# A change to a kernel

A Trainium2 kernel in raw Bass for eight cores. Each change is traced through the code before it is run; then its result is given, and at the end why.

## The inputs

From the reference program:

~~~python
D_MODEL = 1024
BATCH = 8
SEQ = 2048
DEPTH = 1
DEC_BATCH = 128
DEC_SEQ = 8
PAST_LEN = 16384
PAGE_SIZE = 128
D_A = D_MODEL
D_B = D_MODEL
K_A = 3
K_B = 31
PLE_DIM = 256
EPS = 1e-6
LN_EPS = 1e-5
SPLITS = [D_A, 2 * D_A, 3 * D_A, 4 * D_A,
          4 * D_A + D_B, 4 * D_A + 2 * D_B, 4 * D_A + 3 * D_B,
          4 * D_A + 3 * D_B + D_MODEL]
D_IN = 4 * D_A + 3 * D_B + 2 * D_MODEL
kernel_name = "hybrid_shortconv_conformer_conv_decoder_step"
def setup_inputs(seed: int = 0) -> dict:
    key = jax.random.key(seed)
    ks = jax.random.split(key, 24)
    f32 = jnp.float32
    def nrm(k, shape, scale):
        return jax.random.normal(k, shape, f32) * scale
    return {
        "x_prompt": nrm(ks[0], (BATCH, SEQ, D_MODEL), 1.0),
        "x_sample": nrm(ks[1], (DEC_BATCH, DEC_SEQ, D_MODEL), 1.0),
        "state_conv_a": nrm(ks[2], (DEPTH, DEC_BATCH, K_A - 1, D_A), 1.0),
        "state_conv_b": nrm(ks[3], (DEPTH, DEC_BATCH, K_B - 1, D_B), 0.5),
        "p_prompt": nrm(ks[4], (DEPTH, BATCH, SEQ, PLE_DIM), 1.0),
        "p_sample": nrm(ks[5], (DEPTH, DEC_BATCH, DEC_SEQ, PLE_DIM), 1.0),
        "g_mix": 1.0 + nrm(ks[6], (DEPTH, D_MODEL), 0.02),
        "w_in": nrm(ks[7], (DEPTH, D_MODEL, D_IN), D_MODEL ** -0.5),
        "w_conv_a": nrm(ks[8], (DEPTH, K_A, D_A), K_A ** -0.5),
        "w_out_a": nrm(ks[9], (DEPTH, D_A, D_MODEL), D_A ** -0.5),
        "w_conv_b": nrm(ks[10], (DEPTH, K_B, D_B), K_B ** -0.5),
        "b_conv_b": nrm(ks[11], (DEPTH, D_B), 0.02),
        "ln_g": 1.0 + nrm(ks[12], (DEPTH, D_B), 0.02),
        "ln_b": nrm(ks[13], (DEPTH, D_B), 0.02),
        "w_out_b": nrm(ks[14], (DEPTH, D_B, D_MODEL), D_B ** -0.5),
        "w_o": nrm(ks[15], (DEPTH, D_MODEL, D_MODEL), D_MODEL ** -0.5),
        "w_pe": nrm(ks[16], (DEPTH, PLE_DIM, D_MODEL), PLE_DIM ** -0.5),
        "g_ple": 1.0 + nrm(ks[17], (DEPTH, D_MODEL), 0.02),
        "w_pg": nrm(ks[18], (DEPTH, D_MODEL, D_MODEL), D_MODEL ** -0.5),
        "g_final": 1.0 + nrm(ks[19], (D_MODEL,), 0.02),
    }
~~~

## The kernel

This version passes the check below. Parts that the changes do not touch are left out, as marked.

~~~python
import contextlib
import numpy as np
import concourse.bass as bass
import concourse.mybir as mybir
from concourse.bass_utils import run_bass_kernel_spmd
F32 = mybir.dt.float32
BF16 = mybir.dt.bfloat16
AF = mybir.ActivationFunctionType
ALU = mybir.AluOpType
D = 1024
NCH = 8
EPS = 1e-6
LN_EPS = 1e-5
NTOK = 2176
NP = 1024
NS = 128
TM = NP + NS
NPH = 16
NCOL = 64
V_GMIX, V_GPLE, V_B2, V_LNG, V_LNB, V_WCA, V_MK = 0, 8, 16, 24, 32, 40, 64
NV = 66
BLOCKS = [
# ... lines 23 to 25 left out
W = 2 + NCOL
def token_rows():
    rows = []
    for b in BLOCKS:
        for ph in range(NPH):
            rows += [b["t0"] + NPH * i + ph for i in range(NCOL)]
    rows += list(range(2048, NTOK))
    return np.array(rows)
class Sched:
    def __init__(self, nc):
        self.nc = nc
        self.ops = []
        self.last_writer = {}
        self.readers = {}
        self.chan_count = {}
        self.alias = {}
    def add(self, eng, fn, reads=(), writes=(), dma=None):
        idx = len(self.ops)
        chan = eng if dma is None else ("dma", dma)
        writes = list(writes)
        over = writes + [a for w in writes for a in self.alias.get(w, [])]
        deps = set()
        for r in reads:
            w = self.last_writer.get(r)
            if w is not None:
                deps.add(w)
        for r in over:
            w = self.last_writer.get(r)
            if w is not None:
                deps.add(w)
            for rd in self.readers.get(r, {}).values():
                deps.add(rd)
        keep = set()
        for d in deps:
            o = self.ops[d]
            if o["chan"] == eng and dma is None:
                if eng == "pe":
                    continue
            keep.add(d)
        for r in reads:
            self.readers.setdefault(r, {})[chan] = idx
        for r in writes:
            self.last_writer[r] = idx
            self.readers[r] = {}
        seq = None
        if dma is not None:
            seq = self.chan_count.get(chan, 0) + 1
            self.chan_count[chan] = seq
        self.ops.append(dict(eng=eng, chan=chan, fn=fn, deps=keep, dma=dma, seq=seq,
                             signal=dma is not None))
        for d in keep:
            self.ops[d]["signal"] = True
        return idx
    def emit(self, final_wait_eng="sp"):
# ... lines 80 to 82 left out
        for o in ops:
            if o["dma"] is None and o["signal"]:
                cnt[o["chan"]] = cnt.get(o["chan"], 0) + 1
                o["seq"] = cnt[o["chan"]]
        chans = []
        for o in ops:
            if o["signal"] and o["chan"] not in chans:
                chans.append(o["chan"])
        with contextlib.ExitStack() as st:
            sems = {}
            for c in chans:
                nm = "s_" + (c if isinstance(c, str) else "d_" + str(c[1]))
                sems[c] = st.enter_context(nc.semaphore(nm))
            block = st.enter_context(nc.Block())
            final = {}
            for o in ops:
                if o["dma"] is not None:
                    final[o["chan"]] = o["seq"] * 16
            def run(engname, e):
                waited = {}
                for o in ops:
# ... lines 104 to 106 left out
                    for d in o["deps"]:
                        od = ops[d]
                        v = od["seq"] * (16 if od["dma"] is not None else 1)
                        if v > need.get(od["chan"], 0):
                            need[od["chan"]] = v
# ... lines 112 to 117 left out
                    if o["signal"]:
                        ins.then_inc(sems[o["chan"]], 16 if o["dma"] is not None else 1)
                if engname == final_wait_eng:
                    for c, v in final.items():
# ... lines 122 to 124 left out
            def _(e):
                run("pe", e)
            @block.scalar
            def _(e):
                run("act", e)
            @block.vector
            def _(e):
                run("dve", e)
            @block.gpsimd
            def _(e):
                run("pool", e)
            @block.sync
            def _(e):
                run("sp", e)
def build_program():
    nc = bass.Bass("TRN2", target_bir_lowering=False)
    def din(name, shape):
        return nc.dram_tensor(name, shape, F32, kind="ExternalInput").ap()
    def dout(name, shape):
        return nc.dram_tensor(name, shape, F32, kind="ExternalOutput").ap()
# ... lines 145 to 164 left out
    vd = [nc.dram_tensor(f"vd{i}", [NCH, NPH, 128, W], BF16).ap() for i, b in enumerate(BLOCKS)]
    vdn = nc.dram_tensor("vdn", [NCH, 8, 128, 16], BF16).ap()
    st_d = [nc.dram_tensor(f"st{i}", [2, NP + b["ns"]], F32).ap() for i, b in enumerate(BLOCKS)]
    with contextlib.ExitStack() as st:
        def sb(name, shape, dt):
            return st.enter_context(nc.sbuf_tensor("t_" + name, shape, dt))
        S = Sched(nc)
        places = {}
        class Region:
            def __init__(self, name, nbytes):
                self.name = name
                self.f = sb(name, [128, nbytes // 4], F32)
                self.b = self.f.bitcast(BF16)
                places[name] = []
            def at(self, lo, n, dt, res=(), group=None):
                size = 4 if dt == F32 else 2
                for r in res:
                    places[self.name].append((r, lo, lo + n * size, group or r))
                v = self.f if dt == F32 else self.b
                return v[:, lo // size:lo // size + n]
        def finish_alias():
            for lst in places.values():
                for r, lo, hi, g in lst:
                    S.alias.setdefault(r, [])
                    S.alias[r] += [r2 for r2, lo2, hi2, g2 in lst if lo < hi2 and lo2 < hi and g != g2]
        idb = sb("idb", [128, 128], BF16)
        onesq = sb("onesq", [128, 32], F32)
        vecs = sb("vecs", [128, NV], F32)
        mhalf = sb("mhalf", [128, 1], F32)
        halo_v = sb("halo_v", [128, NCH, NPH, 2], BF16)
        hista = sb("hista", [128, NCH, 32], F32)
        halo_s = sb("halo_s", [128, NCH, 2], F32)
        ssq = sb("ssq", [128, 64], F32)
        msq = sb("msq", [128, 64], F32)
        rsd = sb("rsd", [128, 64], F32)
        vkeep = [sb(f"vkeep{i}", [128, 160], F32) for i in range(2)]
        skeep = sb("skeep", [128, NCH, 34], F32)
        uT = sb("uT", [128, NCH, TM], BF16)
        NRING = 14
        ring = [sb(f"ring{i}", [128, D], BF16) for i in range(NRING)]
        YA = Region("ya", NCH * TM * 2)
        yaT = YA.b.rearrange("p (k n) -> p k n", k=NCH)
        for k in range(NCH):
            YA.at(k * TM * 2, TM, BF16, [f"ya{k}"])
        gfin = YA.at(0, D, F32, ["gfin"])
        gmixb = YA.at(4096, D, F32, ["gmixb"])
        pT = YA.at(8192, 2 * TM, BF16, ["pT"]).rearrange("p (q n) -> p q n", q=2)
        CB = Region("c", NCH * TM * 4)
        cbuf = CB.f.rearrange("p (k n) -> p k n", k=NCH)
        cbufb = CB.b.rearrange("p (k n) -> p k n", k=NCH)
        for k in range(NCH):
            o = k * TM * 4
            CB.at(o, TM, F32, [f"c{k}", f"c{k}s"], group=f"c{k}")
            CB.at(o, TM, BF16, [f"yb{k}"])
            CB.at(o + 2 * TM, TM, BF16, [f"m{k}"])
            CB.at(o, D, F32, [f"x{k}"])
        RB = NCOL * W * 2
        WR = Region("wr", 36864)
        R = [WR.at(RB * i, RB // 2, BF16, [f"R{i}_{s}" for s in range(3)], group=f"R{i}") for i in range(2)]
        o = 2 * RB
        RS = [WR.at(o + 2048 * i, D, BF16, [f"RS{i}h", f"RS{i}n"], group=f"RS{i}") for i in range(2)]
        o += 4096
        wcv = [WR.at(o + 4096 * i, 2 * D, BF16, [f"wcv{i}_0", f"wcv{i}_1"], group=f"wcv{i}") for i in range(2)]
        o += 8192
        wcs = [WR.at(o + 2048 * i, D, BF16, [f"wcs{i}"]) for i in range(2)]
        wo_t = [WR.at(2048 * k, D, BF16, [f"wo{k}"]) for k in range(NCH)]
        wpg_t = [WR.at(16384 + 2048 * k, D, BF16, [f"wpg{k}"]) for k in range(NCH)]
        wpe_t = [WR.at(32768 + 2048 * k, D, BF16, [f"wpe{k}"]) for k in range(2)]
        TA = Region("ta", 2 * TM * 4)
        tas = [TA.at(TM * 4 * i, TM, F32, [f"ta{i}"]) for i in range(2)]
        u2T = [TA.at(2048 * i, D, BF16, [f"u2T{i}"]).rearrange("p (k t) -> p k t", k=NCH) for i in range(2)]
        junk = TA.at(4096, D, BF16, ["junk"])
        NTMP = 6
        TP = Region("tmp", NTMP * TM * 4)
        tmp = [TP.at(TM * 4 * i, TM, F32, [f"tmp{i}"]) for i in range(NTMP)]
        Abuf = [TP.at(TM * 4 * i, D, F32, [f"A{i}"]) for i in range(2)]
        Bbuf = [TP.at(TM * 4 * (2 + i), D, F32, [f"B{i}_0", f"B{i}_1"], group=f"B{i}") for i in range(2)]
        ybuf = [TP.at(TM * 4 * (4 + i), D, F32, [f"yt{i}_0", f"yt{i}_1"], group=f"yt{i}") for i in range(2)]
        SX = 128 + NP + 32 + NS
        VB = NPH * W * 2
        XV = Region("xv", max(2 * SX * 4 + 2 * VB + 512, 4 * 4096))
        sext = [XV.at(SX * 4 * i, SX, F32, [f"sext{i}{q}" for q in ("", "l", "h", "g", "n")], group=f"sext{i}")
                for i in range(2)]
        vt = [XV.at(2 * SX * 4 + VB * i, VB // 2, BF16, [f"vt{i}a", f"vt{i}b", f"vt{i}h"], group=f"vt{i}")
              for i in range(2)]
        vn = [XV.at(2 * SX * 4 + 2 * VB + 256 * i, 128, BF16, [f"vn{i}"]) for i in range(2)]
        NXS = 4
        xs = [XV.at(4096 * i, D, F32, [f"xs{i}"]) for i in range(NXS)]
        AC = Region("acc", 2 * TM * 4)
        accs = AC.at(0, TM, F32, ["accs"])
        accq = AC.at(TM * 4, TM, F32, ["accq"])
        xb = [AC.at(2048 * i, D, BF16, [f"xb{i}"]) for i in range(2)]
        xn = [AC.at(4096 + 2048 * i, D, BF16, [f"xn{i}"]) for i in range(2)]
        finish_alias()
        ps = st.enter_context(nc.psum_tensor("ps", [128, 8, 512], F32))
        psb = ps.bitcast(BF16)
        psf = ps.rearrange("p b n -> p (b n)")
        tfree_list = list(range(NTMP))
        def talloc():
            while not tfree_list:
                assert pend or act_pend
                drain(0.01)
                if not tfree_list:
                    act_flush()
            k = tfree_list.pop(0)
            return tmp[k], f"tmp{k}"
        def tfree(r):
            tfree_list.append(int(r[3:]))
        WL = []
        def wcol(c0, j):
            return w_in[c0 * NCH + j, :, :]
        def plan_weights():
            def glu(j):
                return [wcol(5, j), wcol(4, j)]
            def s3w(j):
                return [wcol(2, j), wcol(1, j), wcol(3, j), wcol(0, j)]
            def s5a(j):
                return [wcol(7, j), w_oa[j, :, :]]
            def s5b(j):
                return [wcol(8, j), w_ob[j, :, :]]
# ... lines 285 to 299 left out
        def pump(maxn=4, after=()):
            n = 0
            while n < maxn and wst["nl"] < len(WL) and wst["nl"] - NRING < wst["nd"]:
                n += 1
                t = wst["nl"]
                wst["nl"] += 1
                k = t % NRING
                src = WL[t]
                S.add("pool", lambda e, k=k, src=src: e.dma_start(out=ring[k][:, :], in_=src),
                      reads=after, writes=[f"ring{k}"], dma=f"ring{k}")
        def wuse():
            t = wst["nu"]
            wst["nu"] += 1
            if t >= wst["nl"]:
                pump(NRING)
            assert t < wst["nl"]
            return t % NRING
        def wdone(n=1):
            wst["nd"] += n
            pump()
        stat_ctr = [0]
        def stat_col():
            c = stat_ctr[0] % 64
            stat_ctr[0] += 1
            return c
        def sq_sum(src_ap, src_res, n=D):
            c = stat_col()
            S.add("act", lambda e, c=c: e.activation(out=junk[:, 0:n], in_=src_ap, func=AF.Square,
                                                     accum_out=ssq[:, c:c + 1]),
                  reads=src_res, writes=["junk", f"ssq{c}"])
            return c
        def rs_of(cols, half=False):
            f = 4.0 if half else 1.0
            add, ares = f * EPS, []
            for c in cols:
                S.add("pool", lambda e, c=c, add=add: e.tensor_scalar(
                    out=msq[:, c:c + 1], in0=ssq[:, c:c + 1], scalar1=f / D, scalar2=add,
                    op0=ALU.mult, op1=ALU.add),
                    reads=[f"ssq{c}"] + ares, writes=[f"msq{c}"])
                add, ares = msq[:, c:c + 1], [f"msq{c}"]
            S.add("pool", lambda e, c=c: e.tensor_tensor(out=rsd[:, c:c + 1], in0=msq[:, c:c + 1],
                                                         in1=mhalf[:, 0:1], op=ALU.pow),
                  reads=[f"msq{c}", "mhalf"], writes=[f"rsd{c}"])
            return rsd[:, c:c + 1], f"rsd{c}"
        def rms_stats(src_ap, src_res, half=False):
            return rs_of([sq_sum(src_ap, src_res)], half)
        def vcol(off, j=0):
            return vecs[:, off + j:off + j + 1]
        def tiles_of(b):
            blk = BLOCKS[b]
            return [blk["row0"] + 128 * i for i in range((NP + blk["ns"]) // 128)]
        def next_count(t, nt, nn_all, nn):
            if nn >= nn_all:
                return 0
            return 2 if t == 1 and nn_all - nn > nt - t else 1
        XU = []
        for b in range(len(BLOCKS)):
# ... lines 357 to 366 left out
        def xload(upto):
            while xst["nl"] < min(upto, len(XU)):
                u = xst["nl"]
                xst["nl"] += 1
                k = u % NXS
                S.add("sp", lambda e, k=k, r=XU[u]: e.dma_start(out=xs[k], in_=x_d[r:r + 128, :]),
                      writes=[f"xs{k}"], dma=f"xs{k}")
        def xuse(row0):
            u = xst["nu"]
            xst["nu"] += 1
            assert XU[u] == row0 and u < xst["nl"], (u, row0, xst["nl"])
            return u
        def xdone(u):
            xst["done"].add(u)
            while xst["nd"] in xst["done"]:
                xst["nd"] += 1
            xload(min(xst["nd"] + NXS, xst["cap"]))
        pend = []
        def bg(cost, fn):
            pend.append((cost, fn))
        def drain(budget=99.0):
            while pend and budget > 0:
                c, fn = pend.pop(0)
                budget -= c
                fn()
        act_pend = []
        def act_flush():
            while act_pend:
                act_pend.pop(0)()
        S.add("sp", lambda e: e.dma_start(out=cbuf[:, 0, 0:D], in_=x_d[0:128, :]), writes=["x0"], dma="x0")
        S.add("pool", lambda e: e.dma_start(out=idb[:], in_=ident_d), writes=["idb"], dma="idb")
        S.add("sp", lambda e: e.dma_start(out=vecs[:], in_=vecs_d), writes=["vecs"], dma="vecs")
        for i in range(1, 8):
# ... lines 400 to 405 left out
        S.add("dve", lambda e: e.tensor_scalar(out=vecs[:, V_B2:V_B2 + 8], in0=vecs[:, V_B2:V_B2 + 8], scalar1=2.0,
                                               scalar2=None, op0=ALU.mult), reads=["vecs"], writes=["vecs"])
        S.add("act", lambda e: e.activation(out=ssq[:, 63:64], in_=onesq[:, 0:1], func=AF.Square),
              reads=["onesq"], writes=["ssq63"])
        S.add("act", lambda e: e.activation(out=ssq[:, 63:64], in_=onesq[:, 0:1], func=AF.Tanh),
              reads=["onesq"], writes=["ssq63"])
        pump(2)
        RESIDENT = []
        def plan_resident():
            for nm, t, src, nk in (("wo", wo_t, w_o, NCH), ("wpg", wpg_t, w_pg, NCH), ("wpe", wpe_t, w_pe, 2)):
                for k in range(nk):
                    RESIDENT.append(lambda nm=nm, t=t, src=src, k=k: S.add("pool", lambda e: e.dma_start(
                        out=t[k], in_=src[128 * k:128 * k + 128, :]),
                        writes=[f"{nm}{k}"], dma=f"{nm}{k}"))
                    if nm == "wpg":
                        act_scale.append(k)
        act_scale = []
        def resident(n):
            for _ in range(n):
                if RESIDENT:
                    RESIDENT.pop(0)()
        def scale_wpg(n):
            for _ in range(n):
                if act_scale and len(RESIDENT) <= 9 - act_scale[0]:
                    k = act_scale.pop(0)
                    S.add("act", lambda e, k=k: e.activation(out=wpg_t[k], in_=wpg_t[k], func=AF.Copy,
                                                             scale=vcol(V_GPLE, k)),
                          reads=[f"wpg{k}", "vecs"], writes=[f"wpg{k}"])
        def do_block(bi, blk):
            ns = blk["ns"]
            T = NP + ns
            TQ = T // 4
            last = bi == len(BLOCKS) - 1
            tiles = tiles_of(bi)
            nt = len(tiles)
            nxt = tiles_of(bi + 1) if not last else []
            nslot = 3 if not ns else 2
            nb = 2 if not ns else 3
            slot_ctr = [0]
            chunks = [(0, 512), (512, 1024)] + ([(1024, T)] if ns else [])
            def salloc():
                b = (slot_ctr[0] % nslot) * nb
                slot_ctr[0] += 1
                return b
            def pres(b):
                return [f"ps{b + i}" for i in range(nb)]
            def pf(b, lo=0, hi=T):
                return psf[:, 512 * b + lo:512 * b + hi]
            def mm(b, k_, k, lo, hi, src, res):
                S.add("pe", lambda e: e.matmul(
                    psf[:, 512 * b + lo:512 * b + hi], lhsT=ring[k_][:, 128 * k:128 * k + 128],
                    rhs=src[:, k, lo:hi], start=(k == 0), stop=(k == NCH - 1), skip_group_check=True),
                    reads=[f"ring{k_}"] + res, writes=[f"ps{b + lo // 512}"])
            def ures(lo, hi):
                return [f"uT{t}" for t in range(lo // 128, (hi + 127) // 128)]
            def unit_u():
                b, k_ = salloc(), wuse()
                for lo, hi in chunks:
                    for k in range(NCH):
                        mm(b, k_, k, lo, hi, uT, ures(lo, hi))
                wdone()
                return b
            def unit_w(src, sres):
                b, k_ = salloc(), wuse()
                for k in range(NCH):
                    for lo, hi in chunks:
                        mm(b, k_, k, lo, hi, src, [f"{sres}{k}"])
                wdone()
                return b
            def pv(a):
                return a.rearrange("p (h n) -> p h n", h=NPH)
            def wcv_load(j):
                v = j % 2
                S.add("pool", lambda e: e.dma_start(out=wcs[v][0:96, :], in_=w_cv[j, :, :]),
                      writes=[f"wcs{v}"], dma=f"wcs{v}")
                if ns:
                    S.add("pool", lambda e: e.dma_start(out=RS[v][0:80, :], in_=sbh_d[j, :, :]),
                          writes=[f"RS{v}h"], dma=f"RS{v}h")
            def wcv_spread(j):
                v = j % 2
                for c in range(2):
                    S.add("act", lambda e, c=c: e.activation(
                        out=wcv[v][0:96, :].rearrange("p (m c) -> p m c", c=2)[:, :, c], in_=wcs[v][0:96, :],
                        func=AF.Copy, scale=vecs[0:96, V_MK + c:V_MK + c + 1]),
                        reads=[f"wcs{v}", "vecs"], writes=[f"wcv{v}_{c}"])
                if ns:
                    S.add("pool", lambda e: e.tensor_scalar(
                        out=RS[v][0:80, :], in0=RS[v][0:80, :], scalar1=2.0, scalar2=None, op0=ALU.mult),
                        reads=[f"RS{v}h"], writes=[f"RS{v}h"])
# ... lines 495 to 545 left out
            def glu_tanh(j, b):
                tgs[j] = talloc()
                tg, tgr = tgs[j]
                S.add("act", lambda e: e.activation(out=tg[:, 0:T], in_=pf(b), func=AF.Tanh, scale=0.5),
                      reads=pres(b), writes=[tgr])
            def glu(j, mid=None):
                b = unit_u()
                glu_tanh(j, b)
                act_flush()
                if mid is not None:
                    mid()
                bv = unit_u()
                glu_evac(j, b, bv)
                drain(4.6)
# ... lines 560 to 577 left out
                def t2():
                    S.add("dve", lambda e: e.transpose(out=cbuf[:, j, 0:NP], in_=Z[:, 0:NP]),
                          reads=[Zr], writes=[f"c{j}"])
                    tfree(Zr)
                    if not ns:
                        act_pend.append(lambda: stat_sq(j))
                bg(1.3, t2)
            def conv_s(j):
                v = j % 2
                rr = [f"RS{v}h", f"RS{v}n", f"wcv{v}_0", f"wcv{v}_1"]
                for r in range(16):
                    for q in range(4):
                        g = 16 * q + r
                        rhs = RS[v][0:96, 16 * g:16 * g + 16]
                        S.add("pe", lambda e, r=r, q=q, g=g, rhs=rhs: e.matmul(
                            psf[32 * q:32 * q + 32, 3072 + 32 * r:3072 + 32 * r + 32],
                            lhsT=wcv[v][0:96, 32 * g:32 * g + 32],
# ... lines 595 to 604 left out
                def cp_():
                    S.add("act", lambda e: e.copy(
                        out=cbuf[:, j, NP:T].rearrange("p (t q) -> p t q", t=8),
                        in_=Z[:, 512:768].rearrange("p (t q) -> p t q", t=8)[:, :, 0:16]),
                        reads=[Zr], writes=[f"c{j}s"])
                    tfree(Zr)
                    bg(0, lambda: act_pend.append(lambda: stat_sq(j)))
                act_pend.append(cp_)
            def cres(j):
                return [f"c{j}"] + ([f"c{j}s"] if ns else [])
            def stat_sq(j):
                if j == 0:
                    S.add("act", lambda e: e.activation(out=accq[:, 0:T], in_=cbuf[:, j, 0:T], func=AF.Square,
                                                        bias=vcol(V_B2, j)),
                          reads=cres(j) + ["vecs"], writes=["accq"])
                else:
                    tq, tqr = talloc()
                    S.add("act", lambda e: e.activation(out=tq[:, 0:T], in_=cbuf[:, j, 0:T], func=AF.Square,
                                                        bias=vcol(V_B2, j)),
                          reads=cres(j) + ["vecs"], writes=[tqr])
                def acc():
                    if j == 0:
                        S.add("dve", lambda e: e.tensor_scalar(out=accs[:, 0:T], in0=cbuf[:, 0, 0:T],
                                                               scalar1=vcol(V_B2, 0), scalar2=None, op0=ALU.add),
                              reads=cres(0) + ["vecs"], writes=["accs"])
                    else:
                        S.add("dve", lambda e: e.scalar_tensor_tensor(
                            out=accs[:, 0:T], in0=cbuf[:, j, 0:T], scalar=vcol(V_B2, j), in1=accs[:, 0:T],
                            op0=ALU.add, op1=ALU.add),
                            reads=cres(j) + ["accs", "vecs"], writes=["accs"])
                def accs2():
                    S.add("dve", lambda e: e.tensor_tensor(out=accq[:, 0:T], in0=accq[:, 0:T], in1=tq[:, 0:T],
                                                           op=ALU.add),
                          reads=[tqr, "accq"], writes=["accq"])
                    tfree(tqr)
# ... lines 640 to 642 left out
            def s3_chunk(j, mid=None, mid2=None):
                x_ = j % 2
                F = sext[x_]
                sres = f"sext{x_}"
                bh = unit_u()
                th, thr = talloc()
                S.add("act", lambda e: e.copy(out=th[:, 0:T], in_=pf(bh)), reads=pres(bh), writes=[thr])
                S.add("act", lambda e: e.copy(out=F[:, 0:128].rearrange("p (r n) -> p r n", r=2)[:, :, 0:1],
                                              in_=halo_s[:, j, :].unsqueeze(2)),
                      reads=[f"halo_s{j}"], writes=[sres + "h"])
                if ns:
                    S.add("act", lambda e: e.copy(out=F[:, 1152:1184], in_=hista[:, j, :]),
                          reads=["hista"], writes=[sres + "g"])
                wcv_spread(j)
                act_flush()
                if mid2 is not None:
                    mid2()
                bc = unit_u()
# ... lines 661 to 668 left out
                tail = F[:, 128 + 14 * 64:1152].rearrange("p (r n) -> p r n", r=2)
                if mid is not None:
                    mid()
                drain(5.0)
                bz = unit_u()
                tz, tzr = talloc()
                S.add("act", lambda e: e.activation(out=tz[:, 0:T], in_=pf(bz), func=AF.Silu),
                      reads=pres(bz), writes=[tzr])
                S.add("act", lambda e: e.copy(out=F[:, 0:128].rearrange("p (r n) -> p r n", r=2)[:, :, 1:64],
                                              in_=tail[:, :, 0:63]),
                      reads=[sres], writes=[sres + "l"])
                if not last:
                    S.add("act", lambda e: e.copy(out=halo_s[:, j, :].unsqueeze(2), in_=tail[:, :, 63:64]),
                          reads=[sres], writes=[f"halo_s{j}"])
                else:
                    S.add("act", lambda e: e.copy(out=skeep[:, j, 0:2].unsqueeze(2), in_=tail[:, :, 63:64]),
                          reads=[sres], writes=[f"skeep{j}"])
                    S.add("act", lambda e: e.copy(out=skeep[:, j, 2:34], in_=F[:, 1280:1312]),
                          reads=[sres + "n"], writes=[f"skeep{j}n"])
                act_flush()
                if mid is not None and ns:
                    conv_s(7)
                bb = unit_u()
# ... lines 692 to 696 left out
                def tap(k, lo, hi, base, step, rr):
                    t2, t2r = hold[0]
                    src = F[:, base + step * k:base + step * k + hi - lo]
                    if k == 0:
                        S.add("dve", lambda e: e.tensor_scalar(out=t2[:, lo:hi], in0=src, scalar1=wt[0], scalar2=None,
                                                               op0=ALU.mult), reads=rr, writes=[t2r])
                    else:
                        S.add("dve", lambda e: e.scalar_tensor_tensor(
                            out=t2[:, lo:hi], in0=src, scalar=wt[k], in1=t2[:, lo:hi], op0=ALU.mult, op1=ALU.add),
                            reads=rr + [t2r], writes=[t2r])
                def taps(k):
                    if not hold:
                        hold.append(talloc())
                    tap(k, 0, NP, 0, 64, rres)
                    if ns:
                        tap(k, NP, T, 1152, 16, [sres + "n", sres + "g", "vecs"])
                def prod():
                    t2, t2r = hold[0]
                    S.add("dve", lambda e: e.tensor_tensor(out=yaT[:, j, 0:T], in0=t2[:, 0:T], in1=tz[:, 0:T],
                                                           op=ALU.mult),
                          reads=[t2r, tzr], writes=[f"ya{j}"])
                    tfree(t2r)
                    tfree(tzr)
# ... lines 720 to 722 left out
            def ln_stats():
                for q in range(4):
                    for b, src, nm in ((6, accs, "accs"), (7, accq, "accq")):
                        S.add("pe", lambda e, b=b, q=q, src=src: e.matmul(
                            ps[32 * q:32 * q + 32, b, 0:TQ], lhsT=onesq[:], rhs=src[:, TQ * q:TQ * q + TQ],
                            start=True, stop=True, tile_position=(0, 32 * q), skip_group_check=True),
                            reads=["onesq", nm], writes=[f"ps{b}"])
                tm, tmr = talloc()
                mean, var = tm[:, 0:TQ], tm[:, 288:288 + TQ]
                rn = tm[:, 576:576 + 2 * TQ].rearrange("p (w n) -> p w n", w=2)
                S.add("dve", lambda e: e.tensor_copy(out=mean, in_=ps[:, 6, 0:TQ]), reads=["ps6"], writes=[tmr])
                S.add("dve", lambda e: e.tensor_tensor(out=var, in0=mean, in1=mean, op=ALU.mult),
                      reads=[tmr], writes=[tmr + "v"])
                S.add("dve", lambda e: e.scalar_tensor_tensor(out=var, in0=ps[:, 7, 0:TQ], scalar=4.0 * LN_EPS, in1=var,
                                                              op0=ALU.add, op1=ALU.subtract),
                      reads=["ps7", tmr + "v"], writes=[tmr + "v"])
                S.add("act", lambda e: e.activation(out=var, in_=var, func=AF.Ln),
                      reads=[tmr + "v"], writes=[tmr + "v"])
                S.add("act", lambda e: e.activation(out=rn[:, 0], in_=var, func=AF.Exp, scale=-0.5),
                      reads=[tmr + "v"], writes=[tmr + "r"])
                S.add("dve", lambda e: e.scalar_tensor_tensor(out=rn[:, 1], in0=mean, scalar=-1.0, in1=rn[:, 0],
# ... lines 744 to 752 left out
            def s4_chunk(j):
                bz = unit_u()
                tb, tbr = talloc()
                S.add("act", lambda e: e.activation(out=tb[:, 0:T], in_=pf(bz), func=AF.Silu),
                      reads=pres(bz), writes=[tbr])
                return tb, tbr
            def s4_norm(j):
                tx, txr = talloc()
                S.add("dve", lambda e: e.scalar_tensor_tensor(
                    out=tx[:, 0:T], in0=cbuf[:, j, 0:T], scalar=vcol(V_B2, j), in1=accs[:, 0:T],
                    op0=ALU.add, op1=ALU.mult),
                    reads=cres(j) + ["accs", "vecs"], writes=[txr])
                S.add("dve", lambda e: e.tensor_tensor(out=tx[:, 0:T], in0=tx[:, 0:T], in1=accq[:, 0:T], op=ALU.add),
                      reads=[txr, "accq"], writes=[txr])
                S.add("act", lambda e: e.activation(out=tx[:, 0:T], in_=tx[:, 0:T], func=AF.Silu,
                                                    scale=vcol(V_LNG, j), bias=vcol(V_LNB, j)),
                      reads=[txr, "vecs"], writes=[txr])
                return tx, txr
            def s4_prod(j, t, x):
                S.add("dve", lambda e: e.tensor_tensor(out=cbufb[:, j, 0:T], in0=x[0][:, 0:T], in1=t[0][:, 0:T],
                                                       op=ALU.mult),
                      reads=[x[1], t[1]], writes=[f"yb{j}"])
                tfree(t[1])
                tfree(x[1])
            def s5_gate():
                bg_ = unit_u()
                tg, tgr = talloc()
                S.add("act", lambda e: e.activation(out=tg[:, 0:T], in_=pf(bg_), func=AF.Tanh, scale=0.5),
                      reads=pres(bg_), writes=[tgr])
                return tg, tgr
            def s5_stt(b, tg, tgr, dst, dstr):
                S.add("dve", lambda e: e.scalar_tensor_tensor(out=dst[:, 0:T], in0=tg[:, 0:T], scalar=1.0, in1=pf(b),
                                                              op0=ALU.add, op1=ALU.mult),
                      reads=pres(b) + [tgr], writes=[dstr])
            def s5_a(j, mid=None):
                tg, tgr = s5_gate()
                if mid is not None:
                    mid()
                b = unit_w(yaT, "ya")
                s5_stt(b, tg, tgr, tas[j % 2], f"ta{j % 2}")
                tfree(tgr)
            def s5_b(j):
                tg, tgr = s5_gate()
                b = unit_w(cbufb, "yb")
                s5_stt(b, tg, tgr, tg, tgr)
                S.add("dve", lambda e: e.tensor_tensor(out=cbufb[:, j, TM:TM + T], in0=tas[j % 2][:, 0:T],
                                                       in1=tg[:, 0:T], op=ALU.add),
                      reads=[f"ta{j % 2}", tgr], writes=[f"m{j}"])
                tfree(tgr)
            pair_ctr = [3]
            def palloc():
                p = pair_ctr[0] % 4
                pair_ctr[0] += 1
                return 2 * p
            def pr2(b):
                return [f"ps{b}", f"ps{b + 1}"]
            s6 = {}
            def h2(a):
                return a.rearrange("p (h m) -> p h m", h=2)
            def A_mm(t):
                b = palloc()
                for k in range(NCH):
                    for h in range(2):
                        S.add("pe", lambda e, h=h, k=k: e.matmul(
                            ps[:, b + h, :], lhsT=cbufb[:, k, TM + 128 * t:TM + 128 * t + 128],
                            rhs=wo_t[k][:, 512 * h:512 * h + 512],
                            start=(k == 0), stop=(k == NCH - 1)),
                            reads=[f"m{k}", f"wo{k}"], writes=[f"ps{b + h}"])
                s6["A", t] = b
            def A_stt(t):
                sl, b = t % 2, s6["A", t]
                u = xuse(tiles[t])
                S.add("dve", lambda e: e.scalar_tensor_tensor(
                    out=h2(Abuf[sl]), in0=ps[:, b:b + 2, :], scalar=0.5, in1=h2(xs[u % NXS]),
                    op0=ALU.mult, op1=ALU.add),
                    reads=pr2(b) + [f"xs{u % NXS}"], writes=[f"A{sl}"])
                xdone(u)
            def A_xb(t):
                sl = t % 2
                S.add("act", lambda e: e.copy(out=xb[sl], in_=Abuf[sl]), reads=[f"A{sl}"], writes=[f"xb{sl}"])
            def A_turn_dma(t):
                sl = t % 2
                S.add("sp", lambda e: e.dma_start_transpose(out=u2T[sl], in_=xb[sl]),
                      reads=[f"xb{sl}"], writes=[f"u2T{sl}"], dma=f"u2T{sl}")
            def A_turn_pe(t):
                sl = t % 2
                b = palloc()
                for k in range(NCH):
                    S.add("pe", lambda e, k=k: e.transpose(out=psb[:, b, k * 128:(k + 1) * 128],
                                                           in_=xb[sl][:, k * 128:(k + 1) * 128], identity=idb[:]),
                          reads=[f"xb{sl}", "idb"], writes=pr2(b))
                S.add("dve", lambda e: e.tensor_copy(out=u2T[sl], in_=psb[:, b, :].rearrange("p (k t) -> p k t", t=128)),
                      reads=pr2(b), writes=[f"u2T{sl}"])
            def A_sq(t):
                sl = t % 2
                s6["r2", t] = rms_stats(Abuf[sl], [f"A{sl}"], half=True)
            def pe_mm(t):
                b = palloc()
                for q in range(2):
                    for h in range(2):
                        S.add("pe", lambda e, h=h, q=q: e.matmul(
                            ps[:, b + h, :], lhsT=pT[:, q, 128 * t:128 * t + 128],
                            rhs=wpe_t[q][:, 512 * h:512 * h + 512],
                            start=(q == 0), stop=(q == 1)),
                            reads=["pT", f"wpe{q}"], writes=[f"ps{b + h}"])
                s6["pe", t] = b
            def pg_mm(t, halves=False):
                sl = t % 2
                b = palloc()
                order = [(k, h) for h in range(2) for k in range(NCH)] if halves else \
                    [(k, h) for k in range(NCH) for h in range(2)]
                for k, h in order:
                    S.add("pe", lambda e, h=h, k=k: e.matmul(
                        ps[:, b + h, :], lhsT=u2T[sl][:, k, :], rhs=wpg_t[k][:, 512 * h:512 * h + 512],
                        start=(k == 0), stop=(k == NCH - 1)),
                        reads=[f"u2T{sl}", f"wpg{k}"], writes=[f"ps{b + h}"])
                s6["pg", t] = b
            def cols(h):
                return (0, D) if h is None else (512 * h, 512 * h + 512)
            def rr(nm, h):
                return [nm + "_0", nm + "_1"] if h is None else [f"{nm}_{h}"]
            def pb(b, h):
                return pr2(b) if h is None else [f"ps{b + h}"]
            def G_tanh(t, h=None):
                sl, b = t % 2, s6["pg", t]
                ap, res = s6["r2", t]
                lo, hi = cols(h)
                S.add("act", lambda e: e.activation(out=Bbuf[sl][:, lo:hi], in_=psf[:, 512 * b + lo:512 * b + hi],
                                                    func=AF.Tanh, scale=ap),
                      reads=pb(b, h) + [res], writes=rr(f"B{sl}", h))
            def E1(t, h=None):
                sl, b = t % 2, s6["pe", t]
                lo, hi = cols(h)
                S.add("dve", lambda e: e.scalar_tensor_tensor(
                    out=Bbuf[sl][:, lo:hi], in0=Bbuf[sl][:, lo:hi], scalar=1.0, in1=psf[:, 512 * b + lo:512 * b + hi],
                    op0=ALU.add, op1=ALU.mult),
                    reads=pb(b, h) + rr(f"B{sl}", h), writes=rr(f"B{sl}", h))
            def E2(t, h=None):
                sl = t % 2
                lo, hi = cols(h)
                S.add("dve", lambda e: e.scalar_tensor_tensor(
                    out=Bbuf[sl][:, lo:hi], in0=Bbuf[sl][:, lo:hi], scalar=0.5, in1=Abuf[sl][:, lo:hi],
                    op0=ALU.mult, op1=ALU.add),
                    reads=rr(f"B{sl}", h) + [f"A{sl}"], writes=rr(f"B{sl}", h))
            def D_out(t, h=None, eng="sp"):
                sl = t % 2
                ap, res = s6["r3", t]
                lo, hi = cols(h)
                S.add("dve", lambda e: e.scalar_tensor_tensor(
                    out=ybuf[sl][:, lo:hi], in0=Bbuf[sl][:, lo:hi], scalar=ap, in1=gfin[:, lo:hi],
                    op0=ALU.mult, op1=ALU.mult),
                    reads=rr(f"B{sl}", h) + [res, "gfin"], writes=rr(f"yt{sl}", h))
                S.add(eng, lambda e: e.dma_start(out=y_d[tiles[t]:tiles[t] + 128, lo:hi], in_=ybuf[sl][:, lo:hi]),
                      reads=rr(f"yt{sl}", h), dma=f"yt{sl}" if h is None else f"yth{h}")
            def n_stats(n):
                u = xuse(nxt[n])
                s6["n", n] = (u, rms_stats(xs[u % NXS], [f"xs{u % NXS}"]))
            def n_turn(n):
                u, (ap, res) = s6["n", n]
                sl = n % 2
                S.add("dve", lambda e: e.scalar_tensor_tensor(
                    out=xn[sl], in0=xs[u % NXS], scalar=ap, in1=gmixb, op0=ALU.mult, op1=ALU.mult),
                    reads=[f"xs{u % NXS}", res, "gmixb"], writes=[f"xn{sl}"])
                xdone(u)
                S.add("sp", lambda e: e.dma_start_transpose(out=uT[:, :, 128 * n:128 * n + 128], in_=xn[sl]),
                      reads=[f"xn{sl}"], writes=[f"uT{n}"], dma=f"xn{sl}")
            def head():
                b3 = [salloc(), salloc(), salloc()]
                kw = [wuse(), wuse(), wuse()]
                def stats(t):
                    return rms_stats(cbuf[:, t, 0:D], [f"x{t}"])
                def scale(t, s):
                    S.add("dve", lambda e: e.tensor_scalar(out=xn[t % 2], in0=cbuf[:, t, 0:D], scalar1=s[0], scalar2=None,
                                                           op0=ALU.mult),
                          reads=[f"x{t}", s[1]], writes=[f"xn{t % 2}"])
                def turn(t):
                    b = 6 + t % 2
                    for k in range(NCH):
                        S.add("pe", lambda e, k=k: e.transpose(out=psb[:, b, k * 128:(k + 1) * 128],
                                                               in_=xn[t % 2][:, k * 128:(k + 1) * 128], identity=idb[:]),
                              reads=[f"xn{t % 2}", "idb"], writes=[f"ps{b}"])
                    S.add("dve", lambda e: e.tensor_tensor(
                        out=uT[:, :, 128 * t:128 * t + 128], in0=psb[:, b, :].rearrange("p (k t) -> p k t", t=128),
                        in1=vecs[:, V_GMIX:V_GMIX + 8].unsqueeze(2).to_broadcast([128, NCH, 128]), op=ALU.mult),
                        reads=[f"ps{b}", "vecs"], writes=[f"uT{t}"])
                def part(i, lo, hi):
                    for k in range(NCH):
                        mm(b3[i], kw[i], k, lo, hi, uT, ures(lo, hi))
# ... lines 941 to 977 left out
            for j in range(NCH):
                if j < 7:
                    s3_chunk(j, mid2=(lambda: conv_s(6)) if ns and j == 7 else None)
                    conv(j)
                    if j + 2 < NCH:
# ... lines 983 to 986 left out
            while pend or act_pend:
                act_flush()
                drain()
            if last:
                S.add("sp", lambda e: e.dma_start(out=sk_d, in_=skeep[:]),
                      reads=[f"skeep{j}" for j in range(NCH)] + [f"skeep{j}n" for j in range(NCH)], dma="sk")
# ... lines 993 to 1009 left out
            xload(min(xst["nd"] + NXS, xst["cap"]))
            if not last:
                S.add("sp", lambda e: e.dma_start(
                    out=hist_d.rearrange("s (h d) -> s h d", d=D),
                    in_=sbn_d.rearrange("s (h d) -> s h d", d=D)[:, 8:30, :]), dma="hist")
            for j in range(NCH):
                if j >= 2:
                    s5_a(j)
                s5_b(j)
                resident(2)
                scale_wpg(2)
                if j == 7:
                    pass
            resident(99)
            scale_wpg(99)
            S.add("sp", lambda e: e.dma_start(out=gfin, in_=gfin_d), writes=["gfin"], dma="gfin")
            if nxt:
                S.add("sp", lambda e: e.dma_start(out=gmixb, in_=gmixb_d), writes=["gmixb"], dma="gmixb")
            S.add("pool", lambda e, r0=blk["row0"]: e.dma_start(
                out=pT[:, :, 0:T], in_=pT_d[:, :, r0:r0 + T].rearrange("q p t -> p q t")),
                writes=["pT"], dma="pT")
            A_mm(0)
            A_mm(1)
            A_stt(0)
            A_xb(0)
            A_turn_pe(0)
            A_sq(0)
            nn = 0
            for t in range(nt):
                todo = list(range(nn, nn + next_count(t, nt, len(nxt), nn)))
                nn += len(todo)
                if t > 0:
                    G_tanh(t - 1)
                if t > 0:
                    E1(t - 1)
                    E2(t - 1)
                if t + 1 < nt:
                    A_stt(t + 1)
                for n in todo[:1]:
                    n_stats(n)
                if t + 1 < nt:
                    A_xb(t + 1)
                    A_turn_dma(t + 1)
                if t > 0:
                    s6["r3", t - 1] = rms_stats(Bbuf[(t - 1) % 2], [f"B{(t - 1) % 2}_0", f"B{(t - 1) % 2}_1"])
                if t + 1 < nt:
                    A_sq(t + 1)
                for n in todo[:1]:
                    n_turn(n)
                if t > 0:
                    D_out(t - 1)
                for n in todo[1:]:
                    n_stats(n)
                    n_turn(n)
                pe_mm(t)
                pg_mm(t, halves=(last and t == nt - 1))
                if t + 2 < nt:
                    A_mm(t + 2)
            t = nt - 1
            if last:
                sl = t % 2
                cs = []
                for h in range(2):
                    G_tanh(t, h)
                    E1(t, h)
                    E2(t, h)
                    cs.append(sq_sum(Bbuf[sl][:, 512 * h:512 * h + 512], [f"B{sl}_{h}"], 512))
                s6["r3", t] = rs_of(cs)
                D_out(t, 0, "sp")
                D_out(t, 1, "act")
            else:
                G_tanh(t)
                E1(t)
                E2(t)
                s6["r3", t] = rms_stats(Bbuf[t % 2], [f"B{t % 2}_0", f"B{t % 2}_1"])
                D_out(t)
            assert nn == len(nxt)
        for bi, blk in enumerate(BLOCKS):
            do_block(bi, blk)
        S.emit()
    return nc
_CACHE = {}
def kernel(x_prompt, x_sample, state_conv_a, state_conv_b, p_prompt, p_sample,
           g_mix, w_in, w_conv_a, w_out_a, w_conv_b, b_conv_b, ln_g, ln_b,
           w_out_b, w_o, w_pe, g_ple, w_pg, g_final):
    f = lambda a: np.ascontiguousarray(np.asarray(a, dtype=np.float32))
    x_prompt, x_sample = f(x_prompt), f(x_sample)
    state_conv_a, state_conv_b = f(state_conv_a), f(state_conv_b)
    p_prompt, p_sample = f(p_prompt), f(p_sample)
    NC = 8
    vecs = np.zeros((128, NV), np.float32)
    def fm(v):
        return f(v).reshape(8, 128).T
    vecs[:, V_GMIX:V_GMIX + 8] = fm(g_mix[0])
    vecs[:, V_GPLE:V_GPLE + 8] = fm(g_ple[0])
    vecs[:, V_B2:V_B2 + 8] = fm(b_conv_b[0])
    vecs[:, V_LNG:V_LNG + 8] = fm(ln_g[0])
    vecs[:, V_LNB:V_LNB + 8] = fm(ln_b[0])
    wca = f(w_conv_a[0])
    vecs[:, V_WCA:V_WCA + 24] = wca.reshape(3, 8, 128).transpose(2, 1, 0).reshape(128, 24)
    wcb = f(w_conv_b[0]).reshape(31, NCH, NCOL, 2)
    cv = np.zeros((NCH, 3, NPH, 2, NCOL, NPH), np.float32)
    for s in range(3):
        for pi in range(NPH):
            for po in range(NPH):
                d = NPH * (2 - s) + po - pi
                if 0 <= d < 31:
                    cv[:, s, pi, :, :, po] = wcb[30 - d].transpose(0, 2, 1)
# ... lines 1118 to 1120 left out
    def tiled(w):
        w = f(w)
        n = w.shape[1] // 128
        return np.ascontiguousarray(w.reshape(8, 128, n, 128).transpose(2, 1, 0, 3)).reshape(n, 128, D)
    def bcast(v):
        return np.ascontiguousarray(np.broadcast_to(f(v)[None, :], (128, D)))
# ... lines 1127 to 1139 left out
    for c in range(NC):
# ... lines 1141 to 1153 left out
        in_maps.append(m)
    if "nc" not in _CACHE:
        _CACHE["nc"] = build_program()
    res = run_bass_kernel_spmd(_CACHE["nc"], in_maps, core_ids=list(range(NC)))
    R = res.results
# ... lines 1159 to 1162 left out
    def sk(c):
        return R[c]["sk"].transpose(1, 0, 2).reshape(D, 34)
# ... lines 1165 to 1169 left out
    def nb(c):
        h = R[c]["hist"].reshape(16, 22, D)
        v = vk[c][:, 32:].reshape(D, 8, 16).transpose(2, 1, 0)
        return np.concatenate([h, v], axis=1)
# ... lines 1174 to 1177 left out
~~~

## The check

Each version is built for the chip and then run in the instruction-level simulator with its race detector on. The run must end, and the outputs must be finite and agree with the reference within bounds. A version can fail by a data race, a semaphore race, a deadlock, NaN or inf, wrong values, a read of memory that it has not written, or a refusal by the build. The simulator fills memory that was never written with NaN and refuses most reads of bytes that still belong to an earlier tile.

## Change 1, to the kernel above

~~~diff
--- before.py
+++ after.py
@@ -232,7 +232,7 @@
         wpe_t = [WR.at(32768 + 2048 * k, D, BF16, [f"wpe{k}"]) for k in range(2)]
         TA = Region("ta", 2 * TM * 4)
         tas = [TA.at(TM * 4 * i, TM, F32, [f"ta{i}"]) for i in range(2)]
-        u2T = [TA.at(2048 * i, D, BF16, [f"u2T{i}"]).rearrange("p (k t) -> p k t", k=NCH) for i in range(2)]
+        u2T = [TA.at(2048 * i, D, BF16, [f"u2T{i}_0", f"u2T{i}_1"], group=f"u2T{i}").rearrange("p (k t) -> p k t", k=NCH) for i in range(2)]
         junk = TA.at(4096, D, BF16, ["junk"])
         NTMP = 6
         TP = Region("tmp", NTMP * TM * 4)
@@ -799,7 +799,7 @@
                                                        in1=tg[:, 0:T], op=ALU.add),
                       reads=[f"ta{j % 2}", tgr], writes=[f"m{j}"])
                 tfree(tgr)
-            pair_ctr = [3]
+            pair_ctr = [2]
             def palloc():
                 p = pair_ctr[0] % 4
                 pair_ctr[0] += 1
@@ -833,16 +833,20 @@
             def A_turn_dma(t):
                 sl = t % 2
                 S.add("sp", lambda e: e.dma_start_transpose(out=u2T[sl], in_=xb[sl]),
-                      reads=[f"xb{sl}"], writes=[f"u2T{sl}"], dma=f"u2T{sl}")
+                      reads=[f"xb{sl}"], writes=[f"u2T{sl}_0", f"u2T{sl}_1"], dma=f"u2T{sl}")
             def A_turn_pe(t):
                 sl = t % 2
                 b = palloc()
                 for k in range(NCH):
-                    S.add("pe", lambda e, k=k: e.transpose(out=psb[:, b, k * 128:(k + 1) * 128],
-                                                           in_=xb[sl][:, k * 128:(k + 1) * 128], identity=idb[:]),
-                          reads=[f"xb{sl}", "idb"], writes=pr2(b))
-                S.add("dve", lambda e: e.tensor_copy(out=u2T[sl], in_=psb[:, b, :].rearrange("p (k t) -> p k t", t=128)),
-                      reads=pr2(b), writes=[f"u2T{sl}"])
+                    S.add("pe", lambda e, k=k: e.transpose(
+                        out=psb[:, b + k // 4, (k % 4) * 128:(k % 4) * 128 + 128],
+                        in_=xb[sl][:, k * 128:(k + 1) * 128], identity=idb[:]),
+                          reads=[f"xb{sl}", "idb"], writes=[f"ps{b + k // 4}"])
+                src = [psb[:, b + i, 0:512].rearrange("p (k t) -> p k t", t=128) for i in range(2)]
+                S.add("dve", lambda e: e.tensor_copy(out=u2T[sl][:, 0:4], in_=src[0]),
+                      reads=[f"ps{b}"], writes=[f"u2T{sl}_0"])
+                S.add("act", lambda e: e.copy(out=u2T[sl][:, 4:8], in_=src[1]),
+                      reads=[f"ps{b + 1}"], writes=[f"u2T{sl}_1"])
             def A_sq(t):
                 sl = t % 2
                 s6["r2", t] = rms_stats(Abuf[sl], [f"A{sl}"], half=True)
@@ -865,7 +869,7 @@
                     S.add("pe", lambda e, h=h, k=k: e.matmul(
                         ps[:, b + h, :], lhsT=u2T[sl][:, k, :], rhs=wpg_t[k][:, 512 * h:512 * h + 512],
                         start=(k == 0), stop=(k == NCH - 1)),
-                        reads=[f"u2T{sl}", f"wpg{k}"], writes=[f"ps{b + h}"])
+                        reads=[f"u2T{sl}_{k // 4}", f"wpg{k}"], writes=[f"ps{b + h}"])
                 s6["pg", t] = b
             def cols(h):
                 return (0, D) if h is None else (512 * h, 512 * h + 512)
@@ -1049,14 +1053,15 @@
                     n_stats(n)
                 if t + 1 < nt:
                     A_xb(t + 1)
-                    A_turn_dma(t + 1)
+                    if t + 2 < nt:
+                        A_turn_dma(t + 1)
                 if t > 0:
                     s6["r3", t - 1] = rms_stats(Bbuf[(t - 1) % 2], [f"B{(t - 1) % 2}_0", f"B{(t - 1) % 2}_1"])
                 if t + 1 < nt:
                     A_sq(t + 1)
                 for n in todo[:1]:
                     n_turn(n)
-                if t > 0:
+                if t > 0 and not (last and t == nt - 1):
                     D_out(t - 1)
                 for n in todo[1:]:
                     n_stats(n)
@@ -1065,14 +1070,20 @@
                 pg_mm(t, halves=(last and t == nt - 1))
                 if t + 2 < nt:
                     A_mm(t + 2)
+                elif t + 2 == nt:
+                    A_turn_pe(t + 1)
             t = nt - 1
             if last:
                 sl = t % 2
                 cs = []
+                G_tanh(t, 0)
+                E1(t, 0)
+                E2(t, 0)
+                D_out(t - 1)
+                G_tanh(t, 1)
+                E1(t, 1)
+                E2(t, 1)
                 for h in range(2):
-                    G_tanh(t, h)
-                    E1(t, h)
-                    E2(t, h)
                     cs.append(sq_sum(Bbuf[sl][:, 512 * h:512 * h + 512], [f"B{sl}_{h}"], 512))
                 s6["r3", t] = rs_of(cs)
                 D_out(t, 0, "sp")
~~~

### Trace

1. The hunks, in order.
- TA region: `u2T{i}` becomes `u2T{i}_0`, `u2T{i}_1` in group `u2T{i}`; bytes unchanged, 2048·i to 2048·i+2048.
- `pair_ctr` starts at 2 instead of 3, which shifts every PSUM pair from `palloc`.
- `A_turn_dma` writes both new names on the same channel `u2T{sl}`.
- `A_turn_pe`: transposes go to bank `b + k // 4`, bf16 columns `(k % 4)*128` onward; DVE copies bank b into `u2T[sl][:, 0:4]`, ACT copies bank b+1 into `u2T[sl][:, 4:8]`.
- `pg_mm` reads `u2T{sl}_{k // 4}`.
- `A_turn_dma(t + 1)` only when `t + 2 < nt`.
- `D_out(t - 1)` skipped in the loop at the last trip of the last block.
- `A_turn_pe(t + 1)` added when `t + 2 == nt`.
- Tail: half 0, then `D_out(t - 1)`, half 1, then both `sq_sum`.

2. Aliases. `at` records both names with range [2048i, 2048i+2048) and one group, so `g != g2` keeps the halves apart. `ta0` spans bytes 0 to 4608 and overlaps all four names, so each half's write still waits on readers of `ta0`, and a later `ta0` write waits on readers of each half. `junk` begins at 4096, where `u2T1` ends. The bare name `u2T{sl}` survives only as the DMA channel label and the group name. Writers and readers all use the new names.

3. PSUM pairs when nt = 8. The `BLOCKS` lines are left out; `nt = (NP + ns) // 128` gives 8 or 9. `pair_ctr` is reset in each `do_block`. Does an allocation overwrite a pair before its reader has been added?
- Prologue: A0 count 2, banks 4-5; A1 count 3, banks 6-7; `A_stt(0)` reads 4-5; turn0 count 4, banks 0-1, copied out at once.
- t=0: `A_stt(1)` reads 6-7. pe0 takes 2-3, pg0 4-5, A2 6-7. All three are free.
- t=1: `G_tanh(0)` reads 4-5, `E1(0)` 2-3, `A_stt(2)` 6-7. pe1 0-1, pg1 2-3, A3 4-5.
- Each of trips 1 to 6 reads the three pairs of the previous trip before it allocates three new ones. pe_t has count 5+3t.
- t=5: counts 20, 21, 22 give pe5 0-1, pg5 2-3, A7 4-5.
- t=6: those are read first. Counts 23, 24, 25 give pe6 6-7, pg6 0-1, turn7 2-3. Banks 2-3 held pg5, read by `G_tanh(5)` earlier in this trip, so the transposes carry a wait on that ACT read.
- t=7: `G_tanh(6)` reads 0-1, `E1(6)` 6-7. pe7 count 26, banks 4-5; pg7 count 27, banks 6-7. The tail reads both.
No live pair is reused.

4. nt = 9. t=6: pe6 6-7, pg6 0-1, A8 2-3. t=7: counts 26, 27, 28 give pe7 4-5, pg7 6-7, turn8 0-1, whose last reader `G_tanh(6)` is already added. t=8: pe8 2-3 waits on `A_stt(8)`; pg8 4-5 waits on `E1(7)`. Both readers precede the writes in program order.

5. Starting at banks 4-5. With ns = 0 the `salloc` slots are banks 0, 2, 4; with ns they are 0-2 and 3-5. `A_mm(0)` writes `ps4`, `ps5` by name, and `add` gathers `self.readers.get(r, {})` for each, so it waits on the last `s5_stt` or `s5_gate` read of those banks. The shift costs a stall at most. In the next block, `mm` writes `ps{b + lo // 512}` and waits on the tail's readers in the same way.

6. The new transposes. `psb` is [128, 8, 1024] bf16. For k=0..3 the outputs are columns 0-511 of bank b, for k=4..7 columns 0-511 of bank b+1. The Trainium skill, page "PSUM — Partial Sum Buffer", says a 2-byte PE transpose writes pairs as 4-byte words, overwrites, and lands correctly when runs are unit step, even and word aligned. The offsets are multiples of 256 bytes with 128 elements each. It also clears the bank's bits; the next user of the bank starts with `start=(k == 0)` or `start=(q == 0)`, so no open group is harmed.

7. The two copies. Is there a bank collision? The same page says two engines in one bank and quadrant collide, reads included. DVE reads `ps{b}` after the k=3 transpose, while PE may still write k=4..7 into bank b+1, a different bank. ACT reads `ps{b + 1}` after k=7, its last writer. DVE and ACT read different banks. ScalarE may read bf16 from PSUM at element alignment. Both sources are `psb[:, b + i, 0:512]`, shape [128, 4, 128], exactly the bytes just written, and the destinations are bytes 0-1023 and 1024-2047 of the buffer. The old layout put chunk k at `u2T[:, k]`; chunk k = 4i + j now lands at index 4i + j, the same place.

8. Who fills `u2T` for each tile? Tile 0: `A_turn_pe(0)`. Tiles 1 to nt-2: `A_turn_dma(t + 1)` at trips 0 to nt-3. Tile nt-1: `A_turn_pe` at the end of trip nt-2, before `pg_mm(nt - 1)`. It reads `xb{sl}`, written by `A_xb(t + 1)` in the same trip and not rewritten later. For nt = 9, slot 0 last held tile 6, read by `pg_mm(6)` on PE; each copy writes one half and waits on that half's PE reader and on its DMA writer. `pg_mm(t)` in that trip reads the other slot. For k=0..3 `pg_mm` waits on the DVE copy, for k=4..7 on the ACT copy.

9. Removed last `A_turn_dma`. The channel `u2T{sl}` loses one increment; `seq` and `final` are counted from the ops added, so the waits shrink with it. Each DMA on the channel depends on the previous one as last writer, so two are never in flight on one semaphore. The waiting lines of `run` are left out.

10. Moved `D_out(t - 1)`, nt = 9: t=8, slot 0; tile 7, slot 1. It reads `B1_0`, `B1_1`, `s6["r3", 7]` and `gfin`. Between the old and new position, `G_tanh(8, 0)`, `E1`, `E2` write only `B0_0`. `r3` for tile 7 is set in trip 8 and no `stat_col` call intervenes. It writes `yt1_*`, waiting on the store of tile 5. For nt = 8 the slots swap, with the same separation. Non-last blocks keep the call in the loop.

11. Tail order. Each `sq_sum` reads `B{sl}_{h}` after `E2(t, h)`. ACT runs tanh half 0, tanh half 1, then two squares; DVE runs E1, E2, D_out, E1, E2. `G_tanh(t, 1)` on bank 7 or 5 and `E1(t, 0)` on the pe pair touch different banks. Every dependency points to an earlier op and each engine runs in list order, so no cycle forms.

12. Weighing. No fault was found in bank rotation, names, coverage or the tail. The riskiest new access is the late `A_turn_pe(nt - 1)`, writing a recycled PSUM pair and a recycled `u2T` slot; `writes=[f"ps{b + k // 4}"]` and the per-half writes close it through the reader tracking in `add`. The version is expected to pass.

Verdict before the run: it passes the check (chance of passing: 90 in 100).

### Result

The version passed the check. It also gave the right result on a Trainium2 chip.

## Why change 1 passed

A near version failed with a data race:

~~~text
PsumBankConflict: PSUM bank conflict (core 0): DVE READ(ps) and the earlier Activation READ(ps) both use PSUM bank 0, partitions 0-31, and nothing orders them: the earlier instruction is Activation instruction #150 and engine DVE is only synchronized with Activation instructions through #149.
Prior Instruction I-6764 : ACT TensorCopy out=[dt.bfloat16@t_ta_set+512:[[4608, 128], [1, 512]]] in=[dt.bfloat16@ps_set+512:[[8192, 128], [1, 512]]]  update:S[s_act]++1
Current Instruction I-7690 : DVE TensorCopy out=[dt.bfloat16@t_ta_set:[[4608, 128], [1, 512]]] in=[dt.bfloat16@ps_set:[[8192, 128], [1, 512]]]  update:S[s_dve]++1
~~~

From that version to this one:

~~~diff
--- before.py
+++ after.py
@@ -839,12 +839,13 @@
                 b = palloc()
                 for k in range(NCH):
-                    S.add("pe", lambda e, k=k: e.transpose(out=psb[:, b, k * 128:(k + 1) * 128],
-                                                           in_=xb[sl][:, k * 128:(k + 1) * 128], identity=idb[:]),
-                          reads=[f"xb{sl}", "idb"], writes=pr2(b))
-                src = psb[:, b, :].rearrange("p (k t) -> p k t", t=128)
-                S.add("dve", lambda e: e.tensor_copy(out=u2T[sl][:, 0:4], in_=src[:, 0:4]),
-                      reads=pr2(b), writes=[f"u2T{sl}_0"])
-                S.add("act", lambda e: e.copy(out=u2T[sl][:, 4:8], in_=src[:, 4:8]),
-                      reads=pr2(b), writes=[f"u2T{sl}_1"])
+                    S.add("pe", lambda e, k=k: e.transpose(
+                        out=psb[:, b + k // 4, (k % 4) * 128:(k % 4) * 128 + 128],
+                        in_=xb[sl][:, k * 128:(k + 1) * 128], identity=idb[:]),
+                          reads=[f"xb{sl}", "idb"], writes=[f"ps{b + k // 4}"])
+                src = [psb[:, b + i, 0:512].rearrange("p (k t) -> p k t", t=128) for i in range(2)]
+                S.add("dve", lambda e: e.tensor_copy(out=u2T[sl][:, 0:4], in_=src[0]),
+                      reads=[f"ps{b}"], writes=[f"u2T{sl}_0"])
+                S.add("act", lambda e: e.copy(out=u2T[sl][:, 4:8], in_=src[1]),
+                      reads=[f"ps{b + 1}"], writes=[f"u2T{sl}_1"])
             def A_sq(t):
                 sl = t % 2
~~~

The easiest place to break is the evacuation in `A_turn_pe`, now shared by DVE and ACT. `add` orders a read only after `self.last_writer.get(r)`, so two readers of one name do not wait on each other through that name. The Trainium skill, page "PSUM — Partial Sum Buffer", states that two engines in one bank and quadrant at once collide, reads against reads included.

The near version kept all eight transposes in `psb[:, b, k * 128:(k + 1) * 128]` and gave both copies `reads=pr2(b)`. The message names that pair: DVE reads `ps_set`, ACT reads `ps_set+512`, 512 bf16 each, both in bank 0, the pair that the prologue's third `palloc` gets (count 4). The columns are disjoint, and the message agrees with the skill page that this does not help. Both copies waited on the same last transpose, k=7, since every transpose there has `writes=pr2(b)`. The kernel before the change also kept all eight transposes in one bank (bank 2, with `pair_ctr` starting at 3) and was safe because one DVE `tensor_copy` was its only reader.

The passing version closes it with `out=psb[:, b + k // 4, (k % 4) * 128:(k % 4) * 128 + 128]` and `src = [psb[:, b + i, 0:512]...]`: DVE reads bank b, ACT bank b+1. The names `ps{b}` and `ps{b + 1}` match those banks, so PE writing b+1 during the DVE copy is also clear.

The trace in hindsight. The forecast was right. Step 7 decided it: "DVE and ACT read different banks", the separation that the near version lacked. Step 9 is false in one detail: in a later block, the first DMA on channel `u2T0` (tile 2) has as last writer the prologue's DVE and ACT copies, and the first on channel `u2T1` (tile 1) those of the previous block's late `A_turn_pe`, not the previous DMA. Those copies write the same two names and so come after the previous DMA on their channel, directly or through an earlier copy, and the step's conclusion holds. Step 12 ranked the recycled pair and slot in the late `A_turn_pe` as riskiest; the near version's failure lies in the two copies, in bank 0, likely the prologue call. Steps 3 and 4 ran both nt = 8 and nt = 9 because the `BLOCKS` lines are left out; their counts recount correctly. Step 9 rested on the left-out waiting lines of `run`. The simulator pass settles that doubt for the race detector, and the chip run gave the right result.

To carry over. When a PSUM evacuation is split between VectorE and ScalarE under a scheduler that orders reads only after writes, check that the two sources lie in different banks (or quadrants); disjoint columns of one bank still collide.
